# A change to a kernel

A Trainium2 kernel in Tile. Each change is traced through the code before it is run; then its result is given, and at the end why.

## The inputs

From the reference program:

~~~python
D_MODEL = 1024
BATCH = 1
SEQ = 1024
DEPTH = 2
GRID_W = 64
CTX_LEN = 256
HEAD_DIM = 64
D_MIX = D_MODEL
D_NA = D_MIX // 2
D_ML = D_MIX // 4
D_HY = D_MIX // 4
H_NA = D_NA // HEAD_DIM
H_ML = D_ML // HEAD_DIM
NA_ROWS = 8
NA_COLS = 16
NA_QBLK = 16
NA_KBLK = 2 * NA_COLS
ML_CHUNK = 64
HY_ORDER = 2
HY_EMB = 33
HY_FFN = 64
HY_TARGET = 1e-2
HY_FAST = 0.3
HY_SLOW = 1.5
ROPE_BASE = 10000.0
EPS = 1e-6
SPLIT_SIZES = (D_NA,) * 4 + (D_ML,) * 5 + (4 * H_ML,) + (D_HY,) * 4
N_IN = 4 * D_NA + 5 * D_ML + 4 * H_ML + 4 * D_HY
kernel_name = 'hybrid_natten_mlstm_hyena_block'
_drawn_inputs = setup_inputs
def setup_inputs(seed: int = 0) -> dict:
    key = jax.random.key(seed)
    ks = jax.random.split(key, 24)
    f32 = jnp.float32
    nrm = lambda k, shape, s: s * jax.random.normal(k, shape, f32)
    x = nrm(ks[0], (BATCH, SEQ, D_MODEL), 1.0)
    c = nrm(ks[1], (BATCH, D_MODEL), 1.0)
    ctx = nrm(ks[2], (BATCH, CTX_LEN, D_MODEL), 1.0)
    c_ctx = nrm(ks[3], (D_MODEL,), 0.5)
    w_ada = nrm(ks[4], (DEPTH, D_MODEL, 3 * D_MODEL), 0.5 * D_MODEL ** -0.5)
    b_ada = nrm(ks[5], (DEPTH, 3 * D_MODEL), 0.02)
    g_pre = 1.0 + nrm(ks[6], (DEPTH, D_MODEL), 0.02)
    g_post = 1.0 + nrm(ks[7], (DEPTH, D_MODEL), 0.02)
    w_in = nrm(ks[8], (DEPTH, D_MODEL, N_IN), D_MODEL ** -0.5)
    f_bias = jnp.linspace(3.0, 6.0, H_ML, dtype=f32) + nrm(ks[9], (DEPTH, 2, H_ML), 0.1)
    i_bias = nrm(ks[10], (DEPTH, 2, H_ML), 0.1)
    b_if = jnp.stack([i_bias, f_bias], axis=2)
    conv_ml = nrm(ks[11], (DEPTH, 3, 2 * D_ML), 0.5)
    conv_hy = nrm(ks[12], (DEPTH, 3, 3 * D_HY), 0.5)
    rpb = nrm(ks[13], (DEPTH, H_NA, 2 * NA_ROWS - 1, 2 * NA_COLS - 1), 0.1)
    hf_w1 = nrm(ks[14], (DEPTH, HY_EMB, HY_FFN), HY_EMB ** -0.5)
    hf_b1 = nrm(ks[15], (DEPTH, HY_FFN), 0.1)
    hf_w2 = nrm(ks[16], (DEPTH, HY_FFN, HY_FFN), HY_FFN ** -0.5)
    hf_b2 = nrm(ks[17], (DEPTH, HY_FFN), 0.1)
    hf_w3 = nrm(ks[18], (DEPTH, HY_FFN, HY_ORDER * 2 * D_HY), HY_FFN ** -0.5)
    hf_freq = 1.0 + nrm(ks[19], (DEPTH, 2, HY_FFN), 0.1)
    hy_bias = nrm(ks[20], (DEPTH, HY_ORDER, D_HY), 0.5)
    w_out = nrm(ks[21], (DEPTH, D_MIX, D_MODEL), D_MIX ** -0.5)
    return {'x': x, 'c': c, 'ctx': ctx, 'c_ctx': c_ctx, 'w_ada': w_ada, 'b_ada': b_ada,
            'g_pre': g_pre, 'g_post': g_post, 'w_in': w_in, 'b_if': b_if, 'conv_ml': conv_ml,
            'conv_hy': conv_hy, 'rpb': rpb, 'hf_w1': hf_w1, 'hf_b1': hf_b1, 'hf_w2': hf_w2,
            'hf_b2': hf_b2, 'hf_w3': hf_w3, 'hf_freq': hf_freq, 'hy_bias': hy_bias, 'w_out': w_out}
def setup_inputs(seed=0):
    import zlib
    import numpy as np
    out = dict(_drawn_inputs(seed))
    spreads = {}
    factors = {'g_pre': 2.997, 'g_post': 6.632, 'rpb': 8.0}
    for name, (base, spread) in spreads.items():
        noise = np.random.default_rng([zlib.crc32(name.encode()), seed]).standard_normal(out[name].shape)
        drawn = base * np.exp(spread * noise) if base else spread * noise
        out[name] = jnp.asarray(drawn.astype(out[name].dtype))
    for name, factor in factors.items():
        out[name] = (out[name] * factor).astype(out[name].dtype)
    return out
~~~

## The kernel

This version passes the check below. Parts that the changes do not touch are left out, as marked.

~~~python
import math
from contextlib import ExitStack
import numpy as np
import concourse.bass as bass
import concourse.bacc as bacc
import concourse.tile as tile
from concourse import mybir
from concourse.bass_utils import run_bass_kernel_spmd
F32 = mybir.dt.float32
F32R = mybir.dt.float32r
BF16 = mybir.dt.bfloat16
ACTF = mybir.ActivationFunctionType
ALU = mybir.AluOpType
AX = mybir.AxisListType
PSUM = bass.MemoryType.PSUM
DRAM = bass.MemoryType.DRAM
DM = 1024
L, LC = 1024, 256
LT = L + LC
NH = 256
# ... lines 21 to 23 left out
KT = DM // 128
NCH = LT // 128
QA, KA, VA, ZA = 0, 4, 8, 12
QM, KM, VM, OM, ZM, GM = 16, 18, 20, 22, 24, 26
HV, HX1, HX2, HZ = 27, 29, 31, 33
# ... lines 29 to 32 left out
RAWX, RAWC, RAWN = 1, 1027, 1284
UC = 1026
class Kern:
    def __init__(self, tc, I, out, depth=2):
        self.tc, self.nc, self.I, self.out = tc, tc.nc, I, out
        self.depth = depth
        self.now, self.known, self.streams = 0.0, {}, []
    def mm(self, o, lhsT, rhs, start, stop):
        n = 1
        for d in o.shape[1:]:
            n *= d
        self.now += max(n * (4 if lhsT.dtype == F32 else 1) / 2400.0, 0.06)
        self.nc.tensor.matmul(o, lhsT=lhsT, rhs=rhs, start=start, stop=stop)
    def tr(self, out, in_, identity):
        self.now += out.shape[1] / 1200.0
        self.nc.tensor.transpose(out=out, in_=in_, identity=identity)
    def announce(self, what, after=0.0):
        self.known[what] = self.now + after
    def spawn(self, gen, rank):
        self.streams.append([gen, rank, self.now, None])
        self.streams.sort(key=lambda s: s[1])
    def flow(self):
        while self.streams:
# ... lines 56 to 67 left out
            elif isinstance(r, (int, float)):
                s[2] = self.now + r
            else:
                s[2], s[3] = self.now, r
    def setup(self, es):
        tc, nc, I = self.tc, self.nc, self.I
        self.cp = cp = es.enter_context(tc.tile_pool(name="cp", bufs=1))
        self.wp = es.enter_context(tc.tile_pool(name="wp", bufs=2))
        self.sp = es.enter_context(tc.tile_pool(name="sp", bufs=1))
        self.ps = es.enter_context(tc.tile_pool(name="ps", bufs=1, space=PSUM))
        self.dp = es.enter_context(tc.tile_pool(name="dp", bufs=1, space=DRAM))
        self.ident = cp.tile([128, 128], F32, name="ident")
        nc.sync.dma_start(out=self.ident, in_=I["ident"])
        self.mhalf = cp.tile([128, 8], F32, name="mhalf")
        nc.vector.memset(self.mhalf, -0.5)
        self.ones2 = cp.tile([128, 2], F32, name="ones2")
# ... lines 84 to 89 stand in the diff
        bufs = dict(pj=2, s=3, tp=2, o=1)[tag]
        return self.ps.tile([128, 512], F32, name=name, tag=tag, bufs=bufs)
    def col(self, l, what, i=0):
        base = dict(gpre=0, bada=8, bi=24, cml=25, chy=37, hyb=55, bf=59)[what]
        return self.cols[:, l, base + i:base + i + 1]
    def ada_in(self, pool):
        nc = self.nc
        cr = pool.tile([128, 8, 2], F32, name="cr")
        nc.sync.dma_start(out=cr, in_=self.I["cc"])
        ct = pool.tile([128, 8, 2], F32, name="ct")
        nc.scalar.activation(out=ct, in_=cr, func=ACTF.Tanh, scale=0.5)
        nc.vector.scalar_tensor_tensor(out=ct, in0=ct, scalar=1.0, in1=cr, op0=ALU.add, op1=ALU.mult)
        self.cs = pool.tile([128, 8, 32], F32, name="cs")
        nc.vector.memset(self.cs, 0.0)
        nc.vector.tensor_scalar(out=self.cs[:, :, 0:2], in0=ct, scalar1=0.5, scalar2=None, op0=ALU.mult)
    def ada_part(self, l, pool, t, parts, pace):
# ... lines 106 to 112 stand in the diff
                    q = 2 * i + h
                    self.mm(t[32 * q:32 * q + 32, :], lhsT=self.cs[:, kt, :], rhs=wt[:, h * 512:(h + 1) * 512],
                            start=kt == 0, stop=kt == KT - 1)
    def ada_mod(self, l, pool, pace):
        nc = self.nc
        t0 = self.bank("s", f"ada0_{l}")
        yield from self.ada_part(l, pool, t0, (0, 1), pace)
        m0 = pool.tile([128, 512], F32, name=f"m0_{l}", tag="agg", bufs=1)
        nc.vector.tensor_copy(out=m0, in_=t0)
        yield 1.0
        tp = self.bank("tp", f"adat_{l}")
        for b in range(4):
            self.tr(out=tp[:, b * 128:(b + 1) * 128], in_=m0[:, b * 128:(b + 1) * 128], identity=self.ident)
        tpv = tp.rearrange("p (b q r) -> p q b r", b=4, q=4, r=32)
        modc = self.cp.tile([128, 2, 16], F32, name=f"modc{l}")
        a = self.cp.tile([128, 2, 8], F32, name=f"acol{l}")
# ... lines 129 to 135 left out
    def ada_gate(self, l, pool, pace):
        nc, I = self.nc, self.I
        t1 = self.bank("s", f"ada1_{l}")
# ... lines 139 to 158 left out
    def make_h(self, l, pool, xt, v, c0, wait):
# ... lines 160 to 168 left out
        for hf in range(2):
            tp = self.bank("tp", f"htp{n}_{hf}")
            for j in range(4):
                k = hf * 4 + j
                self.tr(out=tp[:, j * 128:(j + 1) * 128], in_=xt[:, k * 128:(k + 1) * 128], identity=self.ident)
            hf32 = self.stage(f"hf{n}_{hf}")
            for j in range(4):
                k = hf * 4 + j
                nc.vector.tensor_scalar(out=hf32[:, j * 128:(j + 1) * 128], in0=tp[:, j * 128:(j + 1) * 128],
                                        scalar1=acol[:, v, k:k + 1], scalar2=modc[:, v, k:k + 1],
                                        op0=ALU.mult, op1=ALU.add)
            hi = self.hhi[:, hf * 4:hf * 4 + 4, c0:c0 + 128]
            h3 = hf32.rearrange("p (k t) -> p k t", k=4)
            nc.scalar.copy(hi, h3)
            nc.gpsimd.tensor_tensor(out=self.hlo[:, hf * 4:hf * 4 + 4, c0:c0 + 128], in0=h3, in1=hi.bitcast(F32), op=ALU.subtract)
            yield 0.0
        self.announce(f"h{l}_{c0}", 3.5)
    def weights(self, l, blk):
        nc = self.nc
# ... lines 188 to 194 stand in the diff
        nc.scalar.copy(whi, wr)
        nc.gpsimd.tensor_tensor(out=wlo, in0=wr, in1=whi.bitcast(F32), op=ALU.subtract)
        self.wt[l, blk] = whi, wlo
    def proj(self, l, blk, chunks, evac):
# ... lines 199 to 202 left out
        whi, wlo = self.wt.pop((l, blk))
        for c0, w in chunks:
# ... lines 205 to 208 left out
            for k in range(KT):
# ... lines 210 to 219 left out
    def p_raw(self, l, blk, chunks):
        nc = self.nc
        d = self.dp.tile([128, LT], F32, name=f"pr{l}_{blk}")
        self.PR[l][blk] = d
        def evac(pt, c0, w):
# ... lines 225 to 228 left out
    def p_query(self, l, blk, chunks):
        nc = self.nc
        d = self.dp.tile([128, LT], F32, name=f"pr{l}_{blk}")
        self.PR[l][blk] = d
        def evac(pt, c0, w):
# ... lines 234 to 242 left out
    def p_value(self, l, blk):
        nc = self.nc
        d = self.dp.tile([128, 18, 128], F32, name=f"pr{l}_{blk}")
        self.PR[l][blk] = d
        def evac(pt, c0, w):
# ... lines 248 to 260 left out
    def p_gate(self, l, yblk, blk, chunks, oblk=None):
# ... lines 262 to 271 left out
        def ev_o(pt, c0, w):
            t = self.stage(f"so{l}_{blk}_{c0}")
            nc.scalar.activation(out=t[:, :w], in_=pt[:, :w], func=ACTF.Tanh, scale=0.5)
            nc.vector.scalar_tensor_tensor(out=t[:, :w], in0=t[:, :w], scalar=1.0, in1=g[:, c0:c0 + w], op0=ALU.add, op1=ALU.mult)
            nc.sync.dma_start(out=d[:, c0:c0 + w], in_=t[:, :w])
        yield from self.proj(l, blk, chunks, ev_z)
        if oblk is not None:
            yield from self.proj(l, oblk, chunks, ev_o)
    def load_pad(self, l, blk, ctx_too, pool, tag, bufs):
        nc = self.nc
        raw = pool.tile([128, RAWN], F32, name=f"raw{l}_{blk}", tag=tag, bufs=bufs)
        nc.gpsimd.memset(raw[:, 0:1], 0.0)
        nc.gpsimd.memset(raw[:, 1025:1027], 0.0)
        nc.gpsimd.memset(raw[:, RAWN - 1:RAWN], 0.0)
        nc.sync.dma_start(out=raw[:, RAWX:RAWX + L], in_=self.PR[l][blk][:, 0:L])
        if ctx_too:
            nc.sync.dma_start(out=raw[:, RAWC:RAWC + LC], in_=self.PR[l][blk][:, L:LT])
        return raw, (1282 if ctx_too else 1024)
# ... lines 290 to 296 stand in the diff
        nc = self.nc
        MAGIC = 1.5 * 2.0 ** 23
        k = pool.tile([128, 512], F32, name=f"sk{n}", tag="sk", bufs=2)
        nc.vector.tensor_scalar(out=k[:p, :w], in0=arg[:p, :w], scalar1=1.0 / (2 * math.pi), scalar2=MAGIC, op0=ALU.mult, op1=ALU.add)
        nc.vector.tensor_scalar(out=k[:p, :w], in0=k[:p, :w], scalar1=-MAGIC, scalar2=None, op0=ALU.add)
        c1 = 6.28125
        c2 = 2 * math.pi - c1
        nc.vector.scalar_tensor_tensor(out=arg[:p, :w], in0=k[:p, :w], scalar=-c1, in1=arg[:p, :w], op0=ALU.mult, op1=ALU.add)
        nc.vector.scalar_tensor_tensor(out=arg[:p, :w], in0=k[:p, :w], scalar=-c2, in1=arg[:p, :w], op0=ALU.mult, op1=ALU.add)
        nc.vector.tensor_scalar(out=arg[:p, :w], in0=arg[:p, :w], scalar1=-3.1415925, scalar2=3.1415925, op0=ALU.max, op1=ALU.min)
        for o, i in out_parts:
            nc.scalar.activation(out=o, in_=i(arg), func=ACTF.Sin)
    def filt_mlp(self, l, pool, feat, npos, half_of):
        nc, I = self.nc, self.I
        wt = pool.tile([64, 192], F32, name=f"hfw{l}_{npos}", tag="hfw", bufs=1)
        nc.sync.dma_start(out=wt[0:33, 0:64], in_=I["hfw1"][l])
        nc.sync.dma_start(out=wt[:, 64:192], in_=I["hfw2"][l])
# ... lines 314 to 317 left out
        for c in range(npos // 512):
# ... lines 319 to 330 left out
            p2 = self.bank("o", f"f2_{l}_{npos}_{c}")
# ... lines 332 to 340 left out
        pt = self.bank("o", f"fn{n}")
# ... lines 342 to 347 left out
    def filt_tap(self, l, pool, a2, w3, win, acc, p, n):
        nc = self.nc
        wt = pool.tile([128, NH], F32, name=f"win{n}", tag="win", bufs=2)
        nc.sync.dma_start(out=wt, in_=win)
        pt = self.bank("tp", f"tap{n}")
        self.mm(pt, lhsT=a2[:, p * 128:(p + 1) * 128], rhs=w3, start=True, stop=True)
# ... lines 354 to 363 left out
    def filters_x(self, l, pool, m1k, d2):
        nc, I = self.nc, self.I
# ... lines 366 to 375 left out
        for n2 in range(17):
# ... lines 377 to 402 left out
    def filters_c(self, l, pool, fcw):
        nc, I = self.nc, self.I
# ... lines 405 to 407 left out
        a2, w3 = yield from self.filt_mlp(l, pool, I["featc"], 512, half_of)
# ... lines 409 to 411 left out
        for p in range(4):
            kfs.append(self.filt_tap(l, pool, a2, w3, I["winc"][p], acc, p, f"c{l}_{p}"))
# ... lines 414 to 416 left out
        for f in range(4):
            pt = self.bank("s", f"fcs{l}_{f}")
            for p in range(4):
                self.mm(pt, lhsT=fcw[:, p, f * 128:(f + 1) * 128], rhs=kfs[p], start=p == 0, stop=p == 3)
            yield 0.0
            ev = pool.tile([128, 512], F32, name=f"fce{l}_{f}", tag="fe", bufs=3)
# ... lines 423 to 431 stand in the diff
            for j in range(4):
# ... lines 433 to 439 stand in the diff
            if q:
                yield 0.3
            pt = self.bank("s", f"h1{n}_{q}")
# ... lines 443 to 454 stand in the diff
        pas = [None] * 4
        def first(q):
            k1 = pool.tile([128, 4, 128], F32, name=f"k1{n}_{q}", tag="k1", bufs=2)
# ... lines 458 to 466 left out
            if q == 0:
                self.mm(pt[:, 0:128], lhsT=self.d2[:, 1, :], rhs=t1[:, 0, :], start=True, stop=True)
                self.mm(pt[:, 128:512], lhsT=self.d2[:, 0, :], rhs=t1[:, 1:4, :], start=True, stop=True)
            else:
                self.mm(pt, lhsT=self.d2[:, 0, :], rhs=t1[:, q * 4:q * 4 + 4, :], start=True, stop=True)
            zs = pool.tile([128, 512], F32, name=f"zs{n}_{q}", tag="zs", bufs=2)
            nc.scalar.activation(out=zs[0:64], in_=pt[64:128, :], func=ACTF.Copy, scale=-1.0)
            nc.scalar.copy(zs[64:128], pt[0:64, :])
            pa = pool.tile([128, 512], F32, name=f"pa{n}_{q}", tag="pa", bufs=2)
            nc.vector.tensor_tensor(out=pa, in0=pt, in1=k1.rearrange("p g c -> p (g c)"), op=ALU.mult)
            nc.gpsimd.tensor_tensor(out=zs, in0=zs, in1=k2.rearrange("p g c -> p (g c)"), op=ALU.mult)
            nc.vector.tensor_tensor(out=pa, in0=pa, in1=zs, op=ALU.add)
            pas[q] = pa
        def second(q):
            p2 = self.bank("s", f"h3{n}_{q}")
            if q == 0:
                self.mm(p2[:, 0:128], lhsT=self.d2i[:, 1, :], rhs=pas[q][:, 0:128], start=True, stop=True)
# ... lines 484 to 493 stand in the diff
        yield 3.2
        for q in range(4):
            second(q)
            yield 0.0
            if q < 2:
                first(q + 2)
# ... lines 500 to 506 stand in the diff
            if hf:
                yield 1.0
            pt = self.bank("o", f"h4{n}_{hf}")
            for j in range(8):
# ... lines 511 to 522 stand in the diff
        nc.sync.dma_start(out=kc, in_=self.kc[:, :, o * 256 + cb * 128:o * 256 + cb * 128 + 128])
        kx = pool.tile([128, 4, 128], F32, name=f"kcx{n}", tag="k2", bufs=2)
        nc.vector.tensor_copy(out=kx, in_=kc)
        nc.sync.dma_start(out=kx[0:1, 0, :], in_=self.kc[0:1, 1, o * 256 + cb * 128:o * 256 + cb * 128 + 128])
        nc.vector.memset(kx[0:1, 1, :], 0.0)
# ... lines 528 to 534 stand in the diff
        krx, kix = (kx.rearrange("p (a b) c -> p a b c", b=2)[:, :, b, :] for b in range(2))
        pa = pool.tile([128, 2, 2, 128], F32, name=f"cpa{n}", tag="pa", bufs=2)
        pb = pool.tile([128, 2, 2, 128], F32, name=f"cpb{n}", tag="zs", bufs=2)
        nc.vector.tensor_tensor(out=pa[:, :, 0, :], in0=zr, in1=kr, op=ALU.mult)
        nc.vector.tensor_tensor(out=pa[:, :, 1, :], in0=zi, in1=krx, op=ALU.mult)
        nc.vector.tensor_tensor(out=pb[:, :, 0, :], in0=zi, in1=kix, op=ALU.mult)
        nc.vector.tensor_tensor(out=pb[:, :, 1, :], in0=zr, in1=kix, op=ALU.mult)
        nc.vector.tensor_tensor(out=pa[:, :, 0, :], in0=pa[:, :, 0, :], in1=pb[:, :, 0, :], op=ALU.subtract)
        nc.vector.tensor_tensor(out=pa[:, :, 1, :], in0=pa[:, :, 1, :], in1=pb[:, :, 1, :], op=ALU.add)
# ... lines 544 to 594 stand in the diff
        S = slice(64, 100)
        def row(tag):
            return pool.tile([128, LT], F32, name=f"{tag}{l}", tag=tag, bufs=2 if tag == "mraw" else 1)
        gi, fx, bb, t1, t2 = row("mq"), row("mraw"), row("mk"), row("Kn"), row("Cc")
        nm = pool.tile([128, LT], F32R, name=f"gnm{l}", tag="gnm", bufs=1)
        nc.gpsimd.memset(t1, 0.0)
        nc.gpsimd.memset(t2, 1.0)
        nc.gpsimd.memset(t2.rearrange("p (c t) -> p c t", t=128)[:, :, 0:1], 0.0)
        nc.gpsimd.tensor_copy(out=nm, in_=t1)
        yield f"b{l}_{GM}"
        nc.sync.dma_start(out=gi[R], in_=self.PR[l][GM][R, :])
        nc.sync.dma_start(out=fx[R], in_=self.PR[l][GM][S, :])
        nc.vector.tensor_scalar(out=gi[R], in0=gi[R], scalar1=self.col(l, "bi")[R], scalar2=None, op0=ALU.add)
        nc.vector.tensor_scalar(out=fx[R], in0=fx[R], scalar1=self.col(l, "bf")[R], scalar2=None, op0=ALU.add)
        nc.vector.scalar_tensor_tensor(out=bb[R], in0=fx[R], scalar=-1.0, in1=fx[R], op0=ALU.mult, op1=ALU.max)
        nc.scalar.activation(out=bb[R], in_=bb[R], func=ACTF.Exp, scale=-1.0)
        nc.scalar.activation(out=bb[R], in_=bb[R], func=ACTF.Ln, bias=1.0)
# ... lines 612 to 648 left out
        for ti, t in enumerate((t1, t2)):
            for c0 in (0, 4, 8):
                nn = min(4, NCH - c0)
                tp = self.bank("tp", f"gtp{l}_{ti}_{c0}")
# ... lines 653 to 670 left out
    def ml_qk(self, l, pool, blk, i, tag, ctx_too):
        nc = self.nc
        raw, n = self.load_pad(l, blk, ctx_too, pool, "mraw", 2)
# ... lines 674 to 700 left out
        for pr in range(2):
            yield from self.ml_pair(l, pool, pr, nm, nat, dec, upd)
    def ml_pair(self, l, pool, pr, nm, nat, dec, upd):
# ... lines 704 to 709 left out
        vT = pool.tile([128, LT], F32, name=f"mv{n}", tag="mv", bufs=1)
        nc.sync.dma_start(out=vT, in_=self.PR[l][VM + pr])
        Kn = pool.tile([128, NCH, 128], F32, name=f"Kn{n}", tag="Kn", bufs=1)
        Vn = pool.tile([128, NCH, 2, 65], F32, name=f"Vn{n}", tag="Vn", bufs=1)
        nc.vector.memset(Vn[:, :, :, 64:65], 1.0)
        yield 5.0
        for c0 in (0, 4, 8):
            nn = min(4, NCH - c0)
            tp = self.bank("tp", f"vtp{n}_{c0}")
# ... lines 719 to 724 left out
        for c0 in (0, 4, 8):
            nn = min(4, NCH - c0)
            tp = self.bank("tp", f"ktp{n}_{c0}")
# ... lines 728 to 761 left out
        def weights(gi, h):
# ... lines 763 to 765 left out
            st = self.bank("s", f"mst{n}_{c0}_{h}")
# ... lines 767 to 769 left out
            for d in range(2):
# ... lines 771 to 775 left out
                for j, c in enumerate(cc):
                    nc.scalar.activation(out=e[:, j * 128:(j + 1) * 128], in_=xe[:, j * 128:(j + 1) * 128], func=ACTF.Exp,
                                         bias=nat[:, 0, c, d, 2 * pr + h:2 * pr + h + 1])
# ... lines 779 to 820 left out
    def na(self, l, pool, upd):
        nc = self.nc
        HP = [slice(0, 64), slice(64, 128)]
        heads, ys, bias, left = {}, {}, {}, {}
        units = [(hd, cb) for hd in range(8) for cb in (0, 1, 2, 3, 4)[:5 if upd else 4]]
        nu = 5 if upd else 4
        free = dict(s=0.0)
        grid = lambda t: t[:, 0:L].rearrange("p (r c) -> p r c", c=GW)
        def prepare():
            for hd in range(8):
                pr, h = hd // 2, hd % 2
# ... lines 832 to 834 left out
                for blk in (QA, KA, VA):
                    yield f"b{l}_{blk + pr}"
# ... lines 837 to 843 left out
                for x in HP:
                    nc.sync.dma_start(out=qr[x, 0:nq], in_=self.PR[l][QA + pr][p, 0:nq])
                    nc.sync.dma_start(out=kr[x], in_=self.PR[l][KA + pr][p, :])
                nc.scalar.copy(qs[0:64, 0:nq], qr[0:64, 0:nq])
                for c0 in range(0, nq, 256):
                    t = pool.tile([128, 256], F32R, name=f"qt{n}_{c0}", tag="at", bufs=2)
                    nc.scalar.copy(t[64:128], qr[64:128, c0:c0 + 256])
                    nc.vector.tensor_tensor(out=qs[64:128, c0:c0 + 256], in0=qr[64:128, c0:c0 + 256], in1=t[64:128].bitcast(F32), op=ALU.subtract)
                nc.scalar.activation(out=kh, in_=kr, func=ACTF.Copy, scale=0.125)
# ... lines 853 to 864 stand in the diff
                    nc.vector.tensor_tensor(out=Vn[:, t0:t0 + 6, 64:128], in0=tv, in1=hi.bitcast(F32), op=ALU.subtract)
                heads[hd] = qs, kh, kl, Vn
                left[hd] = nu
                self.announce(f"hd{l}_{hd}", 1.5)
        def split(tp, w, nme):
            hi = pool.tile([128, 512], F32R, name=f"ph{nme}", tag="ph", bufs=3)
            lo = pool.tile([128, 512], F32R, name=f"pl{nme}", tag="pl", bufs=3)
            nc.scalar.copy(hi[:, :w], tp[:, :w])
            nc.vector.tensor_tensor(out=lo[:, :w], in0=tp[:, :w], in1=hi[:, :w].bitcast(F32), op=ALU.subtract)
# ... lines 874 to 879 stand in the diff
                nme = f"{l}_{hd}_{cb}"
                yield f"hd{l}_{hd}"
                if h == 0 and hd not in ys:
                    ys[hd] = ys[hd + 1] = pool.tile([128, LT], F32, name=f"ay{l}_{pr}", tag="ay", bufs=1)
# ... lines 884 to 890 stand in the diff
                lat = cb < 4
                q0 = cb * 256 if lat else L
                pls = []
                for hf in range(2):
                    q = qs[:, q0 + hf * 128:q0 + hf * 128 + 128]
                    if lat:
                        cs = slice(CB_START[cb], CB_START[cb] + 32)
                        pl = self.bank("s", f"apl{nme}_{hf}")
                        for i, kk in enumerate((kh, kl)):
                            self.mm(pl[:, 0:384], lhsT=q, rhs=grid(kk)[:, 4 * hf:4 * hf + 12, cs], start=i == 0, stop=i == 1)
                        pls.append(pl)
                        ty = hf * 3 + (0 if cb == 0 else (2 if cb == 3 else 1))
                        if (hd, ty) not in bias:
                            bias[hd, ty] = pool.tile([128, 384], F32, name=f"ab{nme}_{hf}", tag="ab", bufs=4)
# ... lines 905 to 933 stand in the diff
                    groups += [[blk(0, 1), blk(1, 0), blk(0, 2), blk(1, 1)], [blk(0, 0), blk(1, 2)]]
                pts = []
                for gi, g in enumerate(groups):
                    if gi:
                        yield 0.4
                    tp = self.bank("tp", f"apt{nme}_{gi}")
                    for j, x in enumerate(g):
                        self.tr(out=tp[:, j * 128:(j + 1) * 128], in_=x, identity=self.ident)
                    pts.append(split(tp, len(g) * 128, f"{nme}_{gi}"))
                yield 1.2
                po = self.bank("o", f"apo{nme}")
                a, b, f = slice(0, 256), slice(256, 512), slice(0, 256)
                mm = [(16, 0, a, f), (17, 0, b, f)]
                if lat:
                    mm += [(4 + cb, 1, a, f), (8 + cb, 1, b, f), (0 + cb, 2, slice(0, 128), slice(0, 128)), (12 + cb, 2, slice(128, 256), slice(128, 256))]
                k = 0
                for t, g, s, os in mm:
# ... lines 951 to 956 stand in the diff
                    yv = grid(y)[p, :, 16 * cb:16 * cb + 16]
                    shp = lambda t: t.rearrange("p (r c) -> p r c", c=16)
                else:
                    yv, shp = y[p, L:LT], lambda t: t
                nc.vector.tensor_tensor(out=yv, in0=shp(po[p, 0:256]), in1=shp(t[p]), op=ALU.add)
                left[hd] -= 1
                if left[hd] == 0:
                    self.announce(f"na{l}_{hd}")
                    if left.get(hd ^ 1) == 0:
                        ne = LT if upd else L
                        nc.sync.dma_start(out=self.YS[l][pr][:, 0:ne], in_=y[:, 0:ne])
                yield 0.0
# ... lines 969 to 990 stand in the diff
        for tt in range(10 if upd else 8):
            n = f"{l}_{tt}"
# ... lines 993 to 999 stand in the diff
            gr = self.sp.tile([128, KT, 128], F32, name=f"gr{n}", tag="stv", bufs=1)
            nc.sync.dma_start(out=yr, in_=self.YS[l][:, :, c0:c0 + 128].rearrange("b p t -> p b t"))
            nc.sync.dma_start(out=gr, in_=self.GT[l][:, :, c0:c0 + 128].rearrange("b p t -> p b t"))
            yh = pool.tile([128, KT, 128], F32R, name=f"yh{n}", tag="yh", bufs=2)
            nc.vector.tensor_tensor(out=gr, in0=yr, in1=gr, op=ALU.mult)
            nc.scalar.copy(yh, gr)
            nc.vector.tensor_tensor(out=yl, in0=gr, in1=yh.bitcast(F32), op=ALU.subtract)
            xt = (self.sp.tile([128, LT], F32, name=f"xr{n}", tag="gg", bufs=1)[:, 0:DM] if tt % 2 else
                  pool.tile([128, DM], F32, name=f"xr{n}", tag="xr", bufs=1))
            if v == 1:
                src = I["ctx"][c0 - L:c0 - L + 128, :]
            elif l == 0:
                src = I["x"][c0:c0 + 128, :]
            else:
                src = self.xs[c0:c0 + 128, :]
# ... lines 1015 to 1031 left out
            for hf in range(2):
                s = slice(hf * 512, hf * 512 + 512)
                nc.vector.scalar_tensor_tensor(out=pts[hf], in0=pts[hf], scalar=r, in1=gt[:, s], op0=ALU.mult, op1=ALU.mult)
                nc.vector.tensor_tensor(out=xt[:, s], in0=pts[hf], in1=xt[:, s], op=ALU.add)
            if l == self.depth - 1:
                nc.sync.dma_start(out=self.out[c0:c0 + 128, :], in_=xt)
            else:
                if v == 0:
                    nc.sync.dma_start(out=self.xs[c0:c0 + 128, :], in_=xt)
                self.spawn(self.make_h(l + 1, pool, xt, v, c0, 8.0), 0)
    def alloc_h(self, l):
        p = self.tc.alloc_tile_pool(name=f"h{l}", bufs=1, side="right")
        self.hhi = p.tile([128, KT, LT], F32R, name=f"hhi{l}")
        self.hlo = p.tile([128, KT, LT], F32R, name=f"hlo{l}")
        self.hpool = p
    def jobs(self, l):
# ... lines 1048 to 1055 stand in the diff
            yield raw(KM + pr, CHUNKS_ALL)
            yield raw(QM + pr, ch)
            yield raw(VM + pr, CHUNKS_ALL)
        for pr in range(4):
            yield [QA + pr], self.p_query(l, QA + pr, ch)
            yield raw(KA + pr, CHUNKS_ALL)
            yield [VA + pr], self.p_value(l, VA + pr)
        for pr in range(4):
            yield [ZA + pr], self.p_gate(l, pr, ZA + pr, ch)
        for pr in range(2):
            yield [ZM + pr, OM + pr], self.p_gate(l, 4 + pr, ZM + pr, ch, OM + pr)
            yield [HZ + pr], self.p_gate(l, 6 + pr, HZ + pr, ch)
    def projections(self):
        jobs = [(l, j) for l in range(self.depth) for j in self.jobs(l)]
        self.order = [(l, b) for l, (bs, _) in jobs for b in bs]
        self.wt = {}
        for i, (l, (_, g)) in enumerate(jobs):
# ... lines 1073 to 1082 left out
    def filters(self, pool, d2):
        nc = self.nc
        fcw = pool.tile([128, 4, 512], F32, name="fcwa", tag="dft")
# ... lines 1086 to 1091 left out
    def start(self, pool):
# ... lines 1093 to 1096 left out
        def chain(name, *gens):
            for g in gens:
                yield from g
            self.announce(name)
        self.spawn(chain("adas", self.ada_mod(0, pool, 0.8), self.ada_gate(0, pool, 3.0), self.ada_mod(1, pool, 3.0), self.ada_gate(1, pool, 3.0)), 0)
        self.spawn(chain("prologue", self.prologue(pool)), 0)
        self.spawn(chain("filters", self.filters(pool, d2)), 1)
        for x in ("adas", "prologue", "filters"):
            yield x
    def layer(self, l):
        tc, nc, I = self.tc, self.nc, self.I
        upd = l < self.depth - 1
        with tc.tile_pool(name=f"hy{l}", bufs=1, side="left") as pool:
            for nme, shp in (("m1z", [128, 16, 128]), ("m1i", [128, 16, 64]), ("d2", [128, 2, 128]), ("d2i", [128, 2, 128])):
                t = pool.tile(shp, F32, name=f"{nme}_{l}", tag=nme)
# ... lines 1112 to 1118 stand in the diff
            yield from self.na(l, pool, upd)
        wpool = tc.alloc_tile_pool(name=f"wo{l}", bufs=1, side="left")
        wo = self.load_wout(l, wpool)
        yield f"P{l}"
# ... lines 1123 to 1129 stand in the diff
    def mixers(self):
        with self.tc.tile_pool(name="st", bufs=1, side="left") as st:
            yield from self.start(st)
        for l in range(self.depth):
            yield from self.layer(l)
    def run(self, es):
        tc, nc, I = self.tc, self.nc, self.I
        self.setup(es)
        D = self.depth
        self.PR = [dict() for _ in range(D)]
        self.GT = [self.dp.tile([8, 128, LT], F32, name=f"gts{l}") for l in range(D)]
        self.YS = [self.dp.tile([8, 128, LT], F32, name=f"ys{l}") for l in range(D)]
        self.xs = self.dp.tile([L, DM], F32, name="xs")
# ... lines 1143 to 1148 left out
def dft_consts():
    n1 = np.arange(128)[:, None].astype(np.float64)
    slot = np.arange(64)[None, :].astype(np.float64)
    m1k = np.zeros((16, 128, 128))
    for n2 in range(16):
# ... lines 1154 to 1159 left out
    for n2 in range(16):
        par = n2 // 8
        m1z[n2, par::2, :] = m1k[n2, :64, :]
    n2 = np.arange(16)[:, None].astype(np.float64)
# ... lines 1164 to 1208 left out
def dftc_consts():
# ... lines 1210 to 1215 left out
    wr, wi = 2 * np.cos(ph) / 512.0, -2 * np.sin(ph) / 512.0
# ... lines 1217 to 1220 left out
    return dict(fcw=f(fw.reshape(4, 128, 512).transpose(1, 0, 2)), fci=f(iv.reshape(4, 128, 256).transpose(1, 0, 2)))
# ... lines 1222 to 1236 left out
def shape_consts():
# ... lines 1238 to 1240 left out
    n2, n1 = np.meshgrid(np.arange(16), np.arange(128), indexing="ij")
# ... lines 1242 to 1268 left out
    for hf in range(2):
        for ty, cb in enumerate((0, 1, 3)):
# ... lines 1271 to 1335 left out
~~~

## The check

Each version is built for the chip and then run in the instruction-level simulator with its race detector on. The run must end, and the outputs must be finite and agree with the reference within bounds. A version can fail by a data race, a semaphore race, a deadlock, NaN or inf, wrong values, a read of memory that it has not written, or a refusal by the build. The simulator fills memory that was never written with NaN and refuses most reads of bytes that still belong to an earlier tile. Tile gives a tile its slot at its first write; tiles of one tag take their slots in the order in which the code first writes them, while other ready work may be reordered; a deadlock over slots is found when the kernel is built.

## Change 1, to the kernel above

~~~diff
--- before.py
+++ after.py
@@ -84,6 +84,8 @@
         nc.vector.memset(self.ones2, 1.0)
         self.cols = cp.tile([128, 2, 64], F32, name="cols")
         nc.sync.dma_start(out=self.cols, in_=I["cols"])
+        self.zeros = cp.tile([128, 256], F32, name="zeros")
+        nc.vector.memset(self.zeros, 0.0)
         self.identb = cp.tile([128, 128], BF16, name="identb")
         nc.vector.tensor_copy(out=self.identb, in_=self.ident)
     def bank(self, tag, name):
@@ -106,7 +108,7 @@
         nc = self.nc
         for kt in range(KT):
             for i, part in enumerate(parts):
-                wt = pool.tile([128, 1024], F32, name=f"wada_{l}_{part}_{kt}", tag="wad", bufs=2)
+                wt = pool.tile([128, 1024], F32, name=f"wada_{l}_{part}_{kt}", tag="wad", bufs=3)
                 nc.sync.dma_start(out=wt, in_=self.I["wada"][l, kt, :, part * 1024:(part + 1) * 1024])
                 yield pace
                 for h in range(2):
@@ -188,7 +190,7 @@
         if (l, blk) in self.wt:
             return
         n = f"{l}_{blk}"
-        wr = self.wp.tile([128, KT, 128], F32, name=f"wr{n}", tag="wr")
+        wr = self.wp.tile([128, KT, 128], F32, name=f"wr{n}", tag="wr", bufs=1)
         nc.sync.dma_start(out=wr, in_=self.I["wblk"][l, blk])
         whi = self.wp.tile([128, KT, 128], F32R, name=f"wh{n}", tag="wh")
         wlo = self.wp.tile([128, KT, 128], F32R, name=f"wl{n}", tag="wl")
@@ -290,7 +292,7 @@
     def conv3(self, l, raw, n, u, what, i):
         nc = self.nc
         w = [self.col(l, what, i * 3 + t) for t in range(3)]
-        nc.vector.tensor_scalar(out=u[:, :n], in0=raw[:, 1:1 + n], scalar1=w[1], scalar2=None, op0=ALU.mult)
+        nc.scalar.activation(out=u[:, :n], in_=raw[:, 1:1 + n], func=ACTF.Copy, scale=w[1])
         nc.vector.scalar_tensor_tensor(out=u[:, :n], in0=raw[:, 0:n], scalar=w[0], in1=u[:, :n], op0=ALU.mult, op1=ALU.add)
         nc.vector.scalar_tensor_tensor(out=u[:, :n], in0=raw[:, 2:2 + n], scalar=w[2], in1=u[:, :n], op0=ALU.mult, op1=ALU.add)
     def sin_(self, pool, out_parts, arg, p, w, n):
@@ -423,9 +425,9 @@
             nc.scalar.copy(ev, pt)
             nc.sync.dma_start(out=kc[:, f, :], in_=ev)
         self.kc, self.normc = kc, norm
-    def long_conv(self, l, pool, o, cb, z, n, evac):
-        nc = self.nc
-        zt = pool.tile([128, 8, 128], F32, name=f"zt{n}", tag="zt", bufs=1)
+    def long_conv(self, l, pool, o, cb, z, n, evac, gate):
+        nc = self.nc
+        zt = pool.tile([128, 16, 128], F32, name=f"zt{n}", tag="hyT", bufs=2)
         zv = z.rearrange("p (m j) -> p j m", j=8)
         for hf in range(2):
             tp = self.bank("tp", f"ztp{n}_{hf}")
@@ -433,7 +435,6 @@
                 self.tr(out=tp[:, j * 128:(j + 1) * 128], in_=zv[:, hf * 4 + j, :], identity=self.ident)
             nc.scalar.copy(zt[:, hf * 4:hf * 4 + 4, :], tp)
         yield 1.2
-        s1 = pool.tile([128, 16, 128], F32, name=f"s1{n}", tag="hyS", bufs=3)
         d1 = self.dp.tile([2, 16, 64, 128], F32, name=f"d1{n}")
         d1v = d1.rearrange("c g (j n) x -> (c g j) n x", j=4)
         for q in range(4):
@@ -443,12 +444,12 @@
             for j in range(4):
                 n2 = q * 4 + j
                 self.mm(pt[:, j * 128:(j + 1) * 128], lhsT=self.m1z[:, n2, :], rhs=zt[:, n2 % 8, :], start=True, stop=True)
-            (nc.scalar.copy if q % 2 else nc.vector.tensor_copy)(s1[:, q * 4:q * 4 + 4, :], pt)
-            nc.sync.dma_start(out=d1v[:, q * 4:q * 4 + 4, :], in_=s1[:, q * 4:q * 4 + 4, :])
-        t1 = pool.tile([128, 16, 128], F32, name=f"t1{n}", tag="hyS", bufs=3)
+            s1 = pool.tile([128, 4, 128], F32, name=f"s1{n}_{q}", tag="hyQ", bufs=4)
+            (nc.scalar.copy if q % 2 else nc.vector.tensor_copy)(s1, pt)
+            nc.sync.dma_start(out=d1v[:, q * 4:q * 4 + 4, :], in_=s1)
+        t1 = pool.tile([128, 16, 128], F32, name=f"t1{n}", tag="hyT", bufs=2)
         for c in range(2):
             nc.sync.dma_start(out=t1[c * 64:(c + 1) * 64], in_=d1[c].rearrange("g p x -> p g x"))
-        q2 = pool.tile([128, 16, 128], F32, name=f"q2{n}", tag="hyS", bufs=3)
         d2s = self.dp.tile([2, 16, 64, 128], F32, name=f"d2s{n}")
         kcol = slice(o * 256 + cb * 128, o * 256 + cb * 128 + 128)
         ks = self.ks[l]
@@ -484,10 +485,12 @@
                 self.mm(p2[:, 128:512], lhsT=self.d2i[:, 0, :], rhs=pas[q][:, 128:512], start=True, stop=True)
             else:
                 self.mm(p2, lhsT=self.d2i[:, 0, :], rhs=pas[q], start=True, stop=True)
-            (nc.scalar.copy if q % 2 else nc.vector.tensor_copy)(q2[:, q * 4:q * 4 + 4, :], p2)
+            q2 = pool.tile([128, 4, 128], F32, name=f"q2{n}_{q}", tag="hyQ", bufs=4)
+            (nc.scalar.copy if q % 2 else nc.vector.tensor_copy)(q2, p2)
             for c in range(2):
-                nc.sync.dma_start(out=d2s[c, q * 4:q * 4 + 4].rearrange("g p x -> p g x"), in_=q2[c * 64:(c + 1) * 64, q * 4:q * 4 + 4, :])
+                nc.sync.dma_start(out=d2s[c, q * 4:q * 4 + 4].rearrange("g p x -> p g x"), in_=q2[c * 64:(c + 1) * 64])
         yield 9.0
+        xg = yield from gate()
         first(0)
         yield 0.0
         first(1)
@@ -500,7 +503,7 @@
                 yield 2.2
             elif q == 2:
                 yield 1.0
-        s2 = pool.tile([128, 16, 128], F32, name=f"s2{n}", tag="hyS", bufs=3)
+        s2 = pool.tile([128, 16, 128], F32, name=f"s2{n}", tag="hyT", bufs=2)
         nc.sync.dma_start(out=s2, in_=d2s.rearrange("c g (j n) x -> (c g j) n x", j=4))
         yield 9.0
         for hf in range(2):
@@ -511,12 +514,13 @@
                 n2 = hf * 8 + j
                 self.mm(pt[:, j * 64:(j + 1) * 64], lhsT=s2[:, n2, :], rhs=self.m1i[:, n2, :], start=True, stop=True)
             evac(hf, pt)
-    def ctx_conv(self, l, pool, o, cb, z, n):
+        return xg
+    def ctx_conv(self, l, pool, o, cb, z, n, fcw, fci):
         nc = self.nc
         tp = self.bank("tp", f"ctp{n}")
         for j in range(2):
             self.tr(out=tp[:, j * 128:(j + 1) * 128], in_=z[:, j * 128:(j + 1) * 128], identity=self.ident)
-        zt = pool.tile([128, 8, 128], F32, name=f"czt{n}", tag="zt", bufs=1)
+        zt = pool.tile([128, 4, 128], F32, name=f"czt{n}", tag="hyQ", bufs=4)
         nc.scalar.copy(zt[:, 0:2, :], tp[:, 0:256])
         yield 1.0
         kc = pool.tile([128, 4, 128], F32, name=f"kcs{n}", tag="k1", bufs=2)
@@ -528,7 +532,7 @@
         pt = self.bank("s", f"c1{n}")
         for f in range(4):
             for p in range(2):
-                self.mm(pt[:, f * 128:(f + 1) * 128], lhsT=self.fcw[:, p, f * 128:(f + 1) * 128], rhs=zt[:, p, :],
+                self.mm(pt[:, f * 128:(f + 1) * 128], lhsT=fcw[:, p, f * 128:(f + 1) * 128], rhs=zt[:, p, :],
                                  start=p == 0, stop=p == 1)
         zr, zi = (pt.rearrange("p (a b c) -> p a b c", a=2, b=2)[:, :, b, :] for b in range(2))
         kr, ki = (kc.rearrange("p (a b) c -> p a b c", b=2)[:, :, b, :] for b in range(2))
@@ -544,51 +548,52 @@
         yield 4.0
         po = self.bank("o", f"c2{n}")
         for f in range(4):
-            self.mm(po[:, 0:LC], lhsT=pa[:, f // 2, f % 2, :], rhs=self.fci[:, f, :], start=f == 0, stop=f == 3)
+            self.mm(po[:, 0:LC], lhsT=pa[:, f // 2, f % 2, :], rhs=fci[:, f, :], start=f == 0, stop=f == 3)
         return po
     def hyena(self, l, pool, cb, upd):
         nc = self.nc
-        def conv(i):
-            raw, n = self.load_pad(l, (HV, HX1, HX2)[i] + cb, upd, pool, "raw", 1)
-            t = pool.tile([128, 1282], F32, name=f"hu{l}_{cb}_{i}", tag="hu", bufs=3)
+        def conv(i, tag):
+            raw, n = self.load_pad(l, (HV, HX1, HX2)[i] + cb, upd, pool, "raw", 2)
+            t = pool.tile([128, 1282], F32, name=f"hu{l}_{cb}_{i}", tag=tag, bufs=2)
             self.conv3(l, raw, n, t, "chy", i * 2 + cb)
             return t
         yield f"b{l}_{HV + cb}"
-        v = conv(0)
+        v = conv(0, "hv")
+        vl = v[:, 0:L]
+        vv = vl.rearrange("p (n1 n2) -> p n2 n1", n2=16)
         y = self.YS[l][6 + cb]
+        yield 8.0
         for o in range(2):
             bias = self.col(l, "hyb", o * 2 + cb)
             fin = 0.5 if o else 1.0
-            vb = pool.tile([128, L], F32, name=f"vb{l}_{cb}_{o}", tag="vb", bufs=1)
-            nc.scalar.activation(out=vb, in_=v[:, 0:L], func=ACTF.Copy, scale=bias)
-            vv = vb.rearrange("p (n1 n2) -> p n2 n1", n2=16)
-            yield f"b{l}_{(HX1, HX2)[o] + cb}"
-            xg = conv(1 + o)
-            yield 9.0 if o == 0 else 0.0
             def evac(hf, pt):
+                if hf == 0:
+                    nc.scalar.activation(out=vl, in_=vl, func=ACTF.Copy, scale=bias)
                 w = vv[:, hf * 8:hf * 8 + 8, :]
                 nc.vector.scalar_tensor_tensor(out=w, in0=pt.rearrange("p (a b) -> p a b", a=8), scalar=self.normx[l][:, o * 2 + cb:o * 2 + cb + 1],
                                                in1=w, op0=ALU.mult, op1=ALU.add)
-            yield from self.long_conv(l, pool, o, cb, v[:, 0:L], f"{l}_{cb}_{o}", evac)
-            nc.vector.scalar_tensor_tensor(out=v[:, 0:L], in0=vb, scalar=fin, in1=xg[:, 0:L], op0=ALU.mult, op1=ALU.mult)
+            def gate():
+                yield f"b{l}_{(HX1, HX2)[o] + cb}"
+                return conv(1 + o, "hx")
+            xg = yield from self.long_conv(l, pool, o, cb, vl, f"{l}_{cb}_{o}", evac, gate)
+            nc.vector.scalar_tensor_tensor(out=vl, in0=vl, scalar=fin, in1=xg[:, 0:L], op0=ALU.mult, op1=ALU.mult)
             if upd:
-                if o == 0:
-                    fc = pool.tile([128, 2048], F32, name=f"fc{l}_{cb}", tag="hyS", bufs=3)
-                    nc.sync.dma_start(out=fc[:, 0:1024], in_=self.I["fcw"][:, 0:2, :])
-                    nc.sync.dma_start(out=fc[:, 1024:2048], in_=self.I["fci"])
-                    self.fcw = fc[:, 0:1024].rearrange("p (a f) -> p a f", a=2)
-                    self.fci = fc[:, 1024:2048].rearrange("p (a f) -> p a f", a=4)
+                fc = pool.tile([128, 2048], F32, name=f"fc{l}_{cb}_{o}", tag="hyT", bufs=2)
+                nc.sync.dma_start(out=fc[:, 0:1024], in_=self.I["fcw"][:, 0:2, :])
+                nc.sync.dma_start(out=fc[:, 1024:2048], in_=self.I["fci"])
                 vc = v[:, UC:UC + LC]
-                vbc = pool.tile([128, LC], F32, name=f"cvb{l}_{cb}_{o}", tag="vbc", bufs=1)
-                nc.scalar.activation(out=vbc, in_=vc, func=ACTF.Copy, scale=bias)
-                po = yield from self.ctx_conv(l, pool, o, cb, vc, f"{l}_{cb}_{o}")
-                nc.vector.scalar_tensor_tensor(out=vbc, in0=po[:, 0:LC], scalar=self.normc[:, o * 2 + cb:o * 2 + cb + 1], in1=vbc,
+                po = yield from self.ctx_conv(l, pool, o, cb, vc, f"{l}_{cb}_{o}", fc[:, 0:1024].rearrange("p (a f) -> p a f", a=2),
+                                              fc[:, 1024:2048].rearrange("p (a f) -> p a f", a=4))
+                nc.scalar.activation(out=vc, in_=vc, func=ACTF.Copy, scale=bias)
+                nc.vector.scalar_tensor_tensor(out=vc, in0=po[:, 0:LC], scalar=self.normc[:, o * 2 + cb:o * 2 + cb + 1], in1=vc,
                                                op0=ALU.mult, op1=ALU.add)
-                nc.vector.scalar_tensor_tensor(out=vc, in0=vbc, scalar=fin, in1=xg[:, UC:UC + LC], op0=ALU.mult, op1=ALU.mult)
-            yield 3.0
-        nc.sync.dma_start(out=y[:, 0:L], in_=v[:, 0:L])
+                nc.vector.scalar_tensor_tensor(out=vc, in0=vc, scalar=fin, in1=xg[:, UC:UC + LC], op0=ALU.mult, op1=ALU.mult)
+            else:
+                yield 3.0
+        nc.sync.dma_start(out=y[:, 0:L], in_=vl)
         if upd:
             nc.sync.dma_start(out=y[:, L:LT], in_=v[:, UC:UC + LC])
+        self.announce(f"hy{l}_{cb}")
     def ml_gates(self, l, pool):
         nc = self.nc
         R = slice(0, 36)
@@ -853,12 +858,14 @@
                 nc.vector.scalar_tensor_tensor(out=kl, in0=kr, scalar=0.125, in1=kh.bitcast(F32), op0=ALU.mult, op1=ALU.subtract)
                 Vn = pool.tile([128, 18, 128], F32R, name=f"aVn{n}", tag="aVn", bufs=2)
                 for t0 in range(0, 18, 6):
-                    vT = pool.tile([128, 6, 128], F32, name=f"avT{n}_{t0}", tag="avT", bufs=1)
-                    nc.sync.dma_start(out=vT[0:64], in_=self.PR[l][VA + pr][p, t0:t0 + 6, :])
+                    vT = pool.tile([128, 3, 128], F32, name=f"avT{n}_{t0}", tag="avT", bufs=1)
+                    for x, t1 in zip(HP, (t0, t0 + 3)):
+                        nc.sync.dma_start(out=vT[x], in_=self.PR[l][VA + pr][p, t1:t1 + 3, :])
                     yield 3.5
                     tp = self.bank("tp", f"avt{n}_{t0}")
                     for j in range(6):
-                        self.tr(out=tp[:, j * 64:(j + 1) * 64], in_=vT[0:64, j, :], identity=self.ident[0:64, 0:64])
+                        x = HP[j // 3]
+                        self.tr(out=tp[:, j * 64:(j + 1) * 64], in_=vT[x, j % 3, :], identity=self.ident[x, x])
                     tv = tp[:, 0:384].rearrange("p (t d) -> p t d", d=64)
                     hi = Vn[:, t0:t0 + 6, 0:64]
                     nc.scalar.copy(hi, tv)
@@ -874,6 +881,7 @@
             return hi, lo
         def work():
             while units:
+                turn = 8 * nu - len(units)
                 hd, cb = units.pop(0)
                 pr, h = hd // 2, hd % 2
                 p, o = HP[h], HP[1 - h]
@@ -884,7 +892,7 @@
                 y = ys[hd]
                 qs, kh, kl, Vn = heads[hd]
                 yield max(0.0, free["s"] - self.now)
-                free["s"] = self.now + 6.0
+                free["s"] = self.now + 4.0
                 pc = self.bank("s", f"apc{nme}")
                 E = []
                 st = pool.tile([128, 8, 2], F32, name=f"ast{nme}", tag="ast", bufs=3)
@@ -905,29 +913,27 @@
                             nc.sync.dma_start(out=bias[hd, ty], in_=self.I["nab"][l, hd, ty])
                     for i, kk in enumerate((kh, kl)):
                         self.mm(pc[:, hf * 256:hf * 256 + 256], lhsT=q, rhs=kk[:, L:LT], start=i == 0, stop=i == 1)
-                    e = pool.tile([128, 640], F32, name=f"ae{nme}_{hf}", tag="ae", bufs=4)
+                    e = pool.tile([128, 640], F32, name=f"ae{nme}_{hf}", tag="ae", bufs=6)
                     E.append(e)
                     if lat:
                         nc.vector.tensor_tensor_reduce(out=e[:, 0:384], in0=pl[:, 0:384], in1=bias[hd, ty], scale=1.0, scalar=-3e38,
                                                        op0=ALU.add, op1=ALU.max, accum_out=st[:, 0, hf:hf + 1])
+                for hf in range(2):
+                    nc.vector.tensor_tensor_reduce(out=E[hf][:, 384:640], in0=pc[:, hf * 256:hf * 256 + 256], in1=self.zeros, scale=1.0, scalar=-3e38,
+                                                   op0=ALU.add, op1=ALU.max, accum_out=st[:, 1, hf:hf + 1])
                 c = lambda i: st[:, i, :]
-                nc.vector.tensor_reduce(out=c(1), in_=pc.rearrange("p (f k) -> p f k", f=2), op=ALU.max, axis=AX.X)
                 if lat:
                     nc.vector.tensor_tensor(out=c(1), in0=c(0), in1=c(1), op=ALU.max)
                 nc.vector.tensor_scalar(out=c(2), in0=c(1), scalar1=-1.0, scalar2=None, op0=ALU.mult)
-                for hf in range(2):
-                    e = E[hf]
-                    if lat:
-                        nc.scalar.activation(out=e[:, 0:384], in_=e[:, 0:384], func=ACTF.Exp, bias=st[:, 2, hf:hf + 1], accum_out=st[:, 3, hf:hf + 1])
-                    nc.scalar.activation(out=e[:, 384:640], in_=pc[:, hf * 256:hf * 256 + 256], func=ACTF.Exp, bias=st[:, 2, hf:hf + 1],
-                                         accum_out=st[:, 4, hf:hf + 1])
-                if lat:
-                    nc.vector.tensor_tensor(out=c(4), in0=c(3), in1=c(4), op=ALU.add)
+                xs = [e if lat else e[:, 384:640] for e in E]
+                for hf, x in enumerate(xs):
+                    nc.scalar.activation(out=x, in_=x, func=ACTF.Exp, bias=st[:, 2, hf:hf + 1], accum_out=st[:, 4, hf:hf + 1])
                 nc.vector.reciprocal(out=c(5), in_=c(4))
-                for hf in range(2):
-                    x = E[hf] if lat else E[hf][:, 384:640]
+                for hf, x in enumerate(xs):
                     nc.gpsimd.tensor_scalar(out=x, in0=x, scalar1=st[:, 5, hf:hf + 1], scalar2=0.5, op0=ALU.mult, op1=ALU.mult)
-                yield 7.0
+                yield 6.5
+                if turn:
+                    yield f"pv{l}_{turn - 1}"
                 blk = lambda hf, i: E[hf][:, i * 128:(i + 1) * 128]
                 groups = [[blk(0, 3), blk(1, 3), blk(0, 4), blk(1, 4)]]
                 if lat:
@@ -951,6 +957,7 @@
                     for x in pts[g]:
                         self.mm(po[:, os], lhsT=Vn[:, t, :], rhs=x[:, s], start=k == 0, stop=k == 2 * len(mm) - 1)
                         k += 1
+                self.announce(f"pv{l}_{turn}")
                 t = pool.tile([128, 256], F32, name=f"at{nme}", tag="at", bufs=2)
                 nc.scalar.copy(t[p], po[o, 0:256])
                 if lat:
@@ -969,22 +976,22 @@
             self.announce(f"naw{l}_{len(done)}")
             done.append(1)
         done = []
-        self.spawn(work(), 1)
-        self.spawn(work(), 1)
+        for w in range(3):
+            self.spawn(work(), 1)
         self.spawn(prepare(), 1)
-        yield f"naw{l}_0"
-        yield f"naw{l}_1"
+        for w in range(3):
+            yield f"naw{l}_{w}"
     def load_wout(self, l, pool):
         nc = self.nc
         wh = pool.tile([128, KT, DM], F32R, name=f"woh{l}")
         wl = pool.tile([128, KT, DM], F32R, name=f"wol{l}")
         for b in range(KT):
-            wr = self.wp.tile([128, DM], F32, name=f"wor{l}_{b}", tag="wr")
+            wr = self.wp.tile([128, DM], F32, name=f"wor{l}_{b}", tag="wr", bufs=1) if b % 2 else pool.tile([128, DM], F32, name=f"wor{l}_{b}", tag="wor", bufs=1)
             nc.sync.dma_start(out=wr, in_=self.I["wout"][l, b])
             nc.scalar.copy(wh[:, b, :], wr)
             (nc.vector if b % 2 else nc.gpsimd).tensor_tensor(out=wl[:, b, :], in0=wr, in1=wh[:, b, :].bitcast(F32), op=ALU.subtract)
         return wh, wl
-    def out_proj(self, l, pool, wo, upd):
+    def out_proj(self, l, pool, wpool, wo, upd):
         nc, I = self.nc, self.I
         yield 6.0
         wh, wl = wo
@@ -993,7 +1000,7 @@
             c0 = tt * 128
             v = 0 if tt < 8 else 1
             if tt in (0, 8):
-                gt = self.wp.tile([128, DM], F32, name=f"gate{l}_{v}", tag="wr")
+                gt = wpool.tile([128, DM], F32, name=f"gate{l}_{v}", tag="wor", bufs=1)
                 nc.sync.dma_start(out=gt, in_=self.gsc[l][v:v + 1, :].broadcast_to([128, DM]))
             yl = pool.tile([128, KT, 128], F32R, name=f"yl{n}", tag="yl", bufs=2)
             yr = yl.bitcast(F32)
@@ -1048,8 +1055,8 @@
         upd = l < self.depth - 1
         ch = CHUNKS_ALL if upd else CHUNKS_X
         raw = lambda b, c: ([b], self.p_raw(l, b, c))
-        for cb in range(2):
-            for b in (HV, HX1, HX2):
+        for b in (HV, HX1, HX2):
+            for cb in range(2):
                 yield raw(b + cb, ch)
         yield raw(GM, CHUNKS_ALL)
         for pr in range(2):
@@ -1112,7 +1119,9 @@
                 nc.sync.dma_start(out=t, in_=I[nme])
                 setattr(self, nme, t)
             for cb in range(2):
-                yield from self.hyena(l, pool, cb, upd)
+                self.spawn(self.hyena(l, pool, cb, upd), 1)
+            for cb in range(2):
+                yield f"hy{l}_{cb}"
         with tc.tile_pool(name=f"ml{l}", bufs=1, side="left") as pool:
             yield from self.mlstm(l, pool, upd)
         with tc.tile_pool(name=f"na{l}", bufs=1, side="left") as pool:
@@ -1123,7 +1132,7 @@
         if upd:
             self.alloc_h(l + 1)
         with tc.tile_pool(name=f"op{l}", bufs=1, side="left") as pool:
-            yield from self.out_proj(l, pool, wo, upd)
+            yield from self.out_proj(l, pool, wpool, wo, upd)
             if upd:
                 yield f"h{l + 1}_{LT - 128}"
         wpool.release()
~~~

### Trace

1. The hunks, in order.
- `setup`: new `zeros` [128,256] in `cp`, memset on VectorE.
- `ada_part`: tag `wad` goes from 2 to 3 slots.
- `weights`: tag `wr` gets `bufs=1`.
- `conv3`: the first multiply moves to a ScalarE Copy with pointer `scale`.
- `long_conv`: `zt`, `t1`, `s2` go to `hyT` (2 slots). `s1`, `q2` become per-quarter tiles in `hyQ` (4 slots). `gate()` supplies `xg`.
- `ctx_conv`: `czt` goes to `hyQ`. `fcw`, `fci` become arguments.
- `hyena`: tags `hv`, `hx`, `raw` get 2 slots. `vb`, `vbc` are removed and the work is done in place in `v`. `fc` is loaded per order into `hyT`.
- `na.prepare`: `vT` becomes [128,3,128], loaded in two partition halves. The transposes read `vT[x, j % 3, :]` with `self.ident[x, x]` into one `tp` bank.
- `na.work`: `turn`/`pv` ordering, `ae` at 6 slots, context scores copied through `tensor_tensor_reduce`, a single Exp, three workers.
- `load_wout`, `out_proj`: new tag `wor` in `wpool`.
- `jobs`: Hyena blocks reordered.
- `layer`: two `hyena` streams are spawned together.

2. `zeros`, `conv3`, `wr`, `wor`.
- `zeros` is written in `setup`, before `na` reads it. The new `tensor_tensor_reduce` has one PSUM input (`pc`) and one SBUF input, the same form as the call with `bias`.
- The old `vb` line already ran `func=ACTF.Copy, scale=bias` with a `col` pointer, and `w[1]` is also a [128,1] fp32 column. The operand is legal on ScalarE.
- All printed users of `wr` now say `bufs=1`. `gt`, held across eight `tt` trips, has moved to `wor`, so `wr` holds only tiles that die after the copy and the subtract.
- `wor` is used at b = 0, 2, 4, 6, then by `gate_0` at tt 0 and `gate_1` at tt 8. Each tile's readers are issued before the next tile is written. No cycle forms.

3. In-place work in `v`. Is `vl` scaled before its raw values are consumed?
- The transposes `in_=zv[:, hf * 4 + j, :]` read `vl` at the top of `long_conv`. The scale `if hf == 0: nc.scalar.activation(out=vl, in_=vl, ...)` comes at the first `evac`, so Tile orders it after those reads.
- hf 0 adds into n2 0..7 and hf 1 into n2 8..15, after one scale of all 1024 columns. The result is then multiplied by `fin` and `xg`, as before.
- `vc` is transposed inside `ctx_conv` and scaled after it returns. The arithmetic matches the old `vbc` path.
- `bias` and `o` in the closures belong to each generator's own frame and current trip. The values hold.

4. `hyT` with two streams and two slots. Can one stream need two slots at once?
- Stream sequence: `zt` is last read by the h1 matmul at q=3, issued before `t1` is written. `t1` is last read in `first(3)`, before `s2`. `s2` is last read at hf 1, before `fc`. `fc` is read by c1 and c2, before the next `zt`.
- Each stream therefore has at most one `hyT` tile with unissued readers. When stream A writes a new tile, its own previous tile can be released, and B holds at most one slot.
- `zt` writes columns 0:8 and reads `n2 % 8`, so the unwritten half is never read.
- `hv` and `hx` hold one tile per stream. `conv(2,"hx")` comes after the o=0 readers of `xg`.
- `pa` has 2 slots, and each stream holds two tiles across `yield 3.2`. If A holds `pa` 0 and 1, B's `first(0)` waits for `second(0)` of A, which is issued later. That wait can cycle if PSUM `s` (3 banks) fills. The bank line of `first` is left out, and so is the scheduler in `flow`, so the interleave cannot be fixed. A slot deadlock is possible and is not shown.

5. `jobs` order. HV0, HV1, HX1_0, HX1_1, HX2_0, HX2_1. Each stream waits on `b{l}_{HV+cb}`, and `gate` waits on the HX name before `load_pad`. Every `PR` read follows its announcement.

6. `work`.
- `E[hf][:, 384:640]` is written by the new reduce, and `[:, 0:384]` is written when `lat`. For cb=4 only `e[:, 384:640]` is used.
- `c(1)` is written per hf by `accum_out`. One Exp over 640 columns yields the old sum `c(3)+c(4)`.
- `turn` runs 0..39 (or 0..31), and `pv{turn-1}` is announced by the previous unit after its `po` matmuls, so the chain is linear.
- `ae` needs 3 workers × 2 tiles = 6 slots, which matches. `ast` needs 3, which matches. `ph`/`pl` take three groups per turn and are serialised by `pv`.
- `ay` has 1 slot and is first written in turn order.
- `ab` has 4 slots. Within a head, ty pairs run (0,3), (1,4), (1,4), (2,5), and readers are issued in the same segment. No hold outlasts its turn.

7. The new `vT` transposes, t0=0.
- The loads write `vT[0:64]` with tiles 0..2 and `vT[64:128]` with tiles 3..5. All bytes read are written, and t0=6 and t0=12 behave the same way up to tile 17.
- j=0,1,2: `in_=vT[0:64, j, :]`, `ident[0:64, 0:64]`, output `tp[:, 0:192]`, partitions 0..127.
- j=3,4,5: `in_=vT[64:128, j-3, :]`, `ident[64:128, 64:128]`, output `tp[:, 192:384]`, partitions 0..127.
- The values are correct: `ident[64:128,64:128]` is a 64×64 identity, and the column order matches `Vn[:, t0:t0+6]`.
- The Trainium skill, "TensorE: Matmul & The Clock Gate", says the row position of a tile comes from the partition where the operands start. j=2 thus runs in row tile 0 and j=3 in row tile 64. Before the change all six transposes used row tile 0.
- `tp` is one [128,512] fp32 tile, 2 KiB per partition, which is a single bank. Both row tiles write all four quadrants of it.
- The Trainium skill, "PSUM — Partial Sum Buffer", says different row tiles must not access one bank at the same time, that software must synchronise them, and that such writes raise a collision even apart from address overlap.
- What separates j=2 from j=3? They are adjacent instructions in the loop, with no yield, wait or other engine between them. Tile gives two TensorE instructions on one tile queue order only, and the matmul page shows matmuls on different row groups running concurrently. Both DMAs precede the whole loop, and a wait on the second load says nothing about the completion of j=2.
- Nothing printed orders the two row tiles. The conflict arises at the first `avt` tile of head 0 in layer 0, and repeats on every t0 and every head.

8. Space. `wp` loses 4 KiB and `cp` gains 1 KiB. `wad` adds 4 KiB. `na` gains 5 KiB in `ae` and saves 1.5 KiB in `avT`. In Hyena, `hyT` takes 16 KiB and `hyQ` 8 KiB against the old `hyS` 24 KiB. `zt`, `vb` and `vbc` free 9 KiB, while `raw` and the conv tags add about 10 KiB. `wor` adds 4 KiB, offset by `wr`. The totals cannot be formed from the printed lines, and the net growth is small.

9. Weighing. The unordered writes from row tiles 0 and 64 into one `tp` bank in step 7 are certain on every schedule. A slot deadlock over `pa` and the `s` banks in step 4 would be met earlier, at build, but it is only possible and rests on unseen lines. A build refusal of the cross-row-tile bank use cannot be read from the code. The forecast is a PSUM bank conflict reported as a data race in `na.prepare`.

Verdict before the run: it fails with a data race (chance of passing: 14 in 100).

### Result

The version failed with a data race.

~~~text
PsumBankConflict: PSUM bank conflict (core 0): PE WRITE(avt0_0_0_6478) and the earlier PE WRITE(avt0_0_0_6478) both use PSUM bank 6, partitions 0-31, and nothing orders them: the earlier instruction is PE instruction #3127 and engine PE is only synchronized with PE instructions through #3106. PSUM collision: two Tensor Engine matmuls from different row tiles (stationary operands at SBUF partitions 0 and 64, tiling mode 64x128) write the same PSUM bank quadrant (partitions 0-127 and 0-127) without ordering. The PE array runs different row tiles of one tiling mode concurrently; on trn2 this is NRT error 1004 (PSUM_COLLISION) at 4 or more fp32 columns per matmul and silently wrong sums at 1-2 columns.
Prior Instruction I-6481 :  PE Matmult out=[dt.float32@avt0_0_0_6478_set+128:[[512, 128], [1, 64]]] in=[dt.float32@ident_69_set:[[128, 64], [1, 64]], dt.float32@avT0_0_0_6457_set+256:[[384, 64], [1, 128]]] start_tensor_calc=True stop_tensor_calc=True is_transpose=True tile_size=(64, 128) tile_position=(0, 0) 
Current Instruction I-6482 :  PE Matmult wait:S[DMAHW5_49]>=1152 out=[dt.float32@avt0_0_0_6478_set+192:[[512, 128], [1, 64]]] in=[dt.float32@ident_69_set+8256:[[128, 64], [1, 64]], dt.float32@avT0_0_0_6457_set+24576:[[384, 64], [1, 128]]] start_tensor_calc=True stop_tensor_calc=True is_transpose=True tile_size=(64, 128) tile_position=(64, 0) 
~~~

## Trying a fix

Step 7 of the trace found this fault. I-6481 is its j=2, output offset 128, tile_position (0, 0); I-6482 is its j=3, offset 192, tile_position (64, 0). Both write avt0_0_0_6478 in bank 6, while PE is synchronized only through #3106, before #3127. Each row tile needs its own PSUM tile.

~~~diff
--- before.py
+++ after.py
@@ -863,12 +863,12 @@
                         nc.sync.dma_start(out=vT[x], in_=self.PR[l][VA + pr][p, t1:t1 + 3, :])
                     yield 3.5
-                    tp = self.bank("tp", f"avt{n}_{t0}")
-                    for j in range(6):
-                        x = HP[j // 3]
-                        self.tr(out=tp[:, j * 64:(j + 1) * 64], in_=vT[x, j % 3, :], identity=self.ident[x, x])
-                    tv = tp[:, 0:384].rearrange("p (t d) -> p t d", d=64)
-                    hi = Vn[:, t0:t0 + 6, 0:64]
-                    nc.scalar.copy(hi, tv)
-                    nc.vector.tensor_tensor(out=Vn[:, t0:t0 + 6, 64:128], in0=tv, in1=hi.bitcast(F32), op=ALU.subtract)
+                    for x, t1 in zip(HP, (t0, t0 + 3)):
+                        tp = self.bank("tp", f"avt{n}_{t1}")
+                        for j in range(3):
+                            self.tr(out=tp[:, j * 64:(j + 1) * 64], in_=vT[x, j, :], identity=self.ident[x, x])
+                        tv = tp[:, 0:192].rearrange("p (t d) -> p t d", d=64)
+                        hi = Vn[:, t1:t1 + 3, 0:64]
+                        nc.scalar.copy(hi, tv)
+                        nc.vector.tensor_tensor(out=Vn[:, t1:t1 + 3, 64:128], in0=tv, in1=hi.bitcast(F32), op=ALU.subtract)
                 heads[hd] = qs, kh, kl, Vn
                 left[hd] = nu
~~~

Each tp tile now receives transposes from one row tile only, and a reused slot waits for the ScalarE and VectorE readers, which follow the earlier transposes. The two halves still fill Vn tiles t0 to t0+5 in order. No space is added; tp has two slots and each tile is evacuated before the next is asked for. The build already passed once; a remaining risk is a second fault later in na or out_proj. Chance of passing: 83 in 100.

The patched version passed the check.

The pass confirms the cure: each `tp` tile takes transposes from one row tile, and `vT` keeps its two halves; the patched version was not run on a chip. The two row tiles may still overlap in separate banks. Given up is the shared bank: six `tp` tiles per head instead of three, and twelve evacuating instructions instead of six. The other hunks passed only together, so none is proven alone.

## Why change 1 failed

The deciding rule is on the Trainium skill page "PSUM — Partial Sum Buffer": different row tiles must not write one bank × quadrant at once, and software must order them. Disjoint columns do not help. Before the change `vT[0:64, j, :]` fed all six transposes, so one row tile wrote the bank.

On a chip: each write has 64 fp32 columns, and the page gives error 1004 at 4 or more (not run on a chip).

The trace in hindsight. Step 7 decided it. Step 6 is false in "`ph`/`pl` take three groups per turn": context units (cb=4) build one group, and only `lat` units build three. It is also false in "No hold outlasts its turn": `if (hd, ty) not in bias` loads types 1 and 4 at cb=1, and cb=2 reads the same `ab` tiles again in the next unit. Step 4 rested on the left-out bank line of `first` and on `flow`, and step 8 left the space total unformed. The build accepted the failing version, which settles the `pa`/`s` slot deadlock, the space doubt and step 9's possible refusal for it. The patched version keeps the `pa` lines and passed.

To carry over. When a change makes a transpose or matmul read operands from a new start partition such as 64, list every TensorE write into the same PSUM tile. Writes from different row tiles of one tiling mode into one bank × quadrant need a wait or an explicit drain between them, or separate banks; or keep the operands of all these writes in one row tile, as before the change.
